# A change to a kernel

A Trainium2 kernel in Tile for eight cores. Each change is traced through the code before it is run; then its result is given, and at the end why.

## The inputs

From the reference program:

~~~python
D_MODEL = 1024
BATCH = 1
SEQ = 256
DEPTH = 2
GRID_W = 64
Q_BLOCK = 128
HEAD_DIM = 64
ROPE_THETA = 10000.0
EPS = 1e-6
NEG_INF = -1e30
A_HEADS = 8
A_KV_HEADS = 2
B_HEADS = 8
B_BRANCHES = ((128, 1), (512, 4), (2048, 16))
NUM_BUCKETS = 32
REL_MAX_DISTANCE = 1024
C_HEADS = 16
C_Q_RANK = 256
C_KV_RANK = 128
C_NOPE_DIM = 64
C_ROPE_DIM = 32
C_V_DIM = 64
D_FF = 4 * D_MODEL
A_Q_W = A_HEADS * HEAD_DIM
A_KV_W = A_KV_HEADS * HEAD_DIM
B_W = B_HEADS * HEAD_DIM
AB_IN_W = A_Q_W + 2 * A_KV_W + 3 * B_W
AB_OUT_IN = A_Q_W + B_W
C_DOWN_W = C_Q_RANK + C_KV_RANK + C_ROPE_DIM
C_QK_DIM = C_NOPE_DIM + C_ROPE_DIM
C_OUT_IN = C_HEADS * C_V_DIM
N_EVEN = (DEPTH + 1) // 2
N_ODD = DEPTH // 2
kernel_name = "hybrid_gqa_dilated_mla_encoder"
_drawn_inputs = setup_float32
def setup_float32(seed: int = 0) -> dict:
    key = jax.random.key(0)
    ks = jax.random.split(key, 20)
    f32 = jnp.float32
    def w(k, shape, fan_in):
        return jax.random.normal(k, shape, f32) * (fan_in ** -0.5)
    def g(k, shape):
        return 1.0 + 0.02 * jax.random.normal(k, shape, f32)
    return {
        "x": jax.random.normal(ks[0], (BATCH, SEQ, D_MODEL), f32),
        "norm_mix_g": g(ks[1], (DEPTH, D_MODEL)),
        "norm_mlp_g": g(ks[2], (DEPTH, D_MODEL)),
        "ab_w_in": w(ks[3], (N_EVEN, D_MODEL, AB_IN_W), D_MODEL),
        "a_q_norm_g": g(ks[4], (N_EVEN, HEAD_DIM)),
        "a_k_norm_g": g(ks[5], (N_EVEN, HEAD_DIM)),
        "ab_w_out": w(ks[6], (N_EVEN, AB_OUT_IN, D_MODEL), AB_OUT_IN),
        "rel_bias": 0.2 * jax.random.normal(ks[7], (NUM_BUCKETS, B_HEADS), f32),
        "c_w_down": w(ks[8], (N_ODD, D_MODEL, C_DOWN_W), D_MODEL),
        "c_q_norm_g": g(ks[9], (N_ODD, C_Q_RANK)),
        "c_kv_norm_g": g(ks[10], (N_ODD, C_KV_RANK)),
        "c_w_uq": w(ks[11], (N_ODD, C_Q_RANK, C_HEADS * C_QK_DIM), C_Q_RANK),
        "c_w_ukv": w(ks[12], (N_ODD, C_KV_RANK, C_HEADS * (C_NOPE_DIM + C_V_DIM)), C_KV_RANK),
        "c_w_out": w(ks[13], (N_ODD, C_OUT_IN, D_MODEL), C_OUT_IN),
        "mlp_w1": w(ks[14], (DEPTH, D_MODEL, D_FF), D_MODEL),
        "mlp_w2": w(ks[15], (DEPTH, D_FF, D_MODEL), D_FF),
        "final_norm_g": g(ks[16], (D_MODEL,)),
    }
def setup_float32(seed=0):
    import zlib
    import numpy as np
    out = dict(_drawn_inputs(seed))
    spreads = {}
    factors = {'norm_mix_g': 7.994,
     'a_q_norm_g': 8.0,
     'a_k_norm_g': 8.0,
     'c_q_norm_g': 8.0,
     'c_kv_norm_g': 8.0,
     'final_norm_g': 2.841}
    for name, (base, spread) in spreads.items():
        noise = np.random.default_rng([zlib.crc32(name.encode()), seed]).standard_normal(out[name].shape)
        drawn = base * np.exp(spread * noise) if base else spread * noise
        out[name] = __import__('jax').numpy.asarray(drawn.astype(out[name].dtype))
    for name, factor in factors.items():
        out[name] = (out[name] * factor).astype(out[name].dtype)
    return out
def setup_inputs():
    return {k: jnp.asarray(v).astype(jnp.bfloat16) for k, v in setup_float32(0).items()}
~~~

## The kernel

This version passes the check below.

~~~python
import contextlib
import math
import numpy as np
import ml_dtypes
import concourse.bass as bass
from concourse import mybir
BF = mybir.dt.bfloat16
F32 = mybir.dt.float32
FH = mybir.dt.float16
AF = mybir.ActivationFunctionType
OP = mybir.AluOpType
AX = mybir.AxisListType
EPS = 1e-6
C8 = ("core_a", "core_b", "hbm")
def input_shard_spec():
    return {
        "rel_bias": (None, C8),
        "c_w_uq": (None, None, C8),
        "c_w_ukv": (None, None, C8),
        "mlp_w1": (None, None, C8),
        "mlp_w2": (None, C8, None),
    }
def _t5_bucket(off):
    nb, max_exact = 16, 8
    n = np.abs(off)
    nf = np.maximum(n, 1).astype(np.float32)
    large = max_exact + (
        np.log(nf / np.float32(max_exact)).astype(np.float32)
        / np.float32(math.log(1024 / max_exact))
        * np.float32(nb - max_exact)
    ).astype(np.int32)
    large = np.minimum(large, nb - 1)
    return np.where(off > 0, nb, 0) + np.where(n < max_exact, n, large)
def _bf(a):
    return np.asarray(a, np.float32).astype(ml_dtypes.bfloat16)
def _angles(pos, dim):
    inv = (np.float32(10000.0) ** (-np.arange(0, dim, 2, dtype=np.float32) / np.float32(dim))).astype(np.float32)
    return pos.astype(np.float32)[:, None] * inv[None, :]
def _tables():
    off = np.arange(-256, 256)
    cnt = np.zeros(512)
    for w, d in ((128, 1), (512, 4), (2048, 16)):
        side = w // (2 * d) * d
        cnt += (np.abs(off) <= side) & (off % d == 0)
    oh = np.zeros((34, 512), np.float32)
    oh[_t5_bucket(off), np.arange(512)] = 1.0
    lc = np.where(cnt > 0, np.log(np.maximum(cnt, 1)), -1e30).astype(np.float32)
    hi = _bf(lc).astype(np.float32)
    oh[32] = hi
    oh[33] = np.where(cnt > 0, lc - hi, 0)
    pos = np.arange(256)
    ang = np.concatenate([_angles(pos // 64, 32), _angles(pos % 64, 32)], -1)
    c, s = np.cos(ang), np.sin(ang)
    ropea = np.stack([c, -s, s], 1).reshape(2, 128, 3, 32).transpose(1, 2, 0, 3)
    angc = _angles(pos, 32)
    cc, sc = np.cos(angc).T, np.sin(angc).T
    cos32 = np.concatenate([cc, cc], 0)
    sin32 = np.concatenate([-sc, sc], 0)
    sl = np.float32(96**-0.5)
    qtab = np.concatenate([np.full((64, 256), sl), cos32 * sl, sin32 * sl], 0)
    ktab = np.zeros((128, 8, 2, 32), np.float32)
    for r in range(8):
        tok = np.concatenate([16 * r + np.arange(16), 128 + 16 * r + np.arange(16)])
        for b in (64, 96):
            ktab[b : b + 32, r, 0] = cos32[:, tok]
            ktab[b : b + 32, r, 1] = sin32[:, tok]
    p = np.arange(128)
    sel = np.zeros((128, 2, 32), np.float32)
    sel[p, 0, p % 16] = 1
    sel[p, 1, 16 + p % 16] = 1
    blk = (p[:, None] // 4 == p[None, :] // 4).astype(np.float32)
    perm = np.zeros((128, 128), np.float32)
    perm[p, (p % 32) * 4 + p // 32] = 1
    mask = (p[:, None] // 4 == np.arange(32)[None, :]).astype(np.float32)
    mask2 = (p[:, None] % 32 == np.arange(32)[None, :]).astype(np.float32)
    selx = np.zeros((128, 2, 4, 128), np.float32)
    for t in range(2):
        for j in range(4):
            selx[p, t, j, t * 64 + (p % 16) * 4 + j] = 1
    cb = np.concatenate([np.eye(128), np.ones((128, 128)), sel.reshape(128, 64)], 1)
    return dict(
        oh=_bf(oh[:, ::-1]),
        ropea=np.ascontiguousarray(ropea, np.float32).reshape(128, 192),
        qtab=np.ascontiguousarray(qtab, np.float32),
        ktab=np.ascontiguousarray(ktab, np.float32).reshape(128, 512),
        cb=_bf(cb),
        fc=np.concatenate([blk, mask, mask2], 1),
        selx=_bf(np.concatenate([selx.reshape(128, 1024), perm], 1)),
    )
def kernel(tc, ins, outs):
    nc = tc.nc
    T = _tables()
    dram = {k: nc.inline_tensor(v, name=f"tab_{k}") for k, v in T.items()}
    out = outs[0]
    groups = [list(range(8))]
    scr = nc.dram_tensor("bias_scr", [1, 512], F32)
    with contextlib.ExitStack() as st:
        cp = st.enter_context(tc.sbuf_pool(name="consts", bufs=1))
        sb = st.enter_context(tc.sbuf_pool(name="work", bufs=1))
        ps = st.enter_context(tc.psum_pool(name="ps", bufs=7))
        pw = st.enter_context(tc.psum_pool(name="pw", bufs=1))
        def bank(dt=F32):
            n = 512 if dt == F32 else 1024
            return ps.tile([128, n], dt, tag="bank", name="bank")
        ET = mybir.EngineType
        st.enter_context(tc.manual_schedule(engines={ET.PE, ET.Activation, ET.DVE, ET.Pool, ET.SP}))
        MM = nc.tensor.matmul
        TT = nc.vector.tensor_tensor
        ACT = nc.scalar.activation
        D = nc.sync.dma_start
        D2 = nc.scalar.dma_start
        zt = cp.tile([128, 512], BF, name="zt")
        nc.vector.memset(zt[:], 0.0)
        rb = cp.tile([34, 1], BF, name="rb")
        nc.vector.memset(rb[32:34, :], 1.0)
        osc = cp.tile([128, 3, 128], BF, name="osc")
        for i, n in enumerate((1024, 256, 128)):
            nc.gpsimd.memset(osc[:, i, :], 1.0 / n)
        o1024, o256, o128 = osc[:, 0, :], osc[:, 1, :], osc[:, 2, :]
        epst = cp.tile([128, 1], F32, name="epst")
        nc.vector.memset(epst[:], EPS)
        x = ins["x"][0]
        xs = cp.tile([128, 2, 1024], BF, name="xs")
        xr = x.rearrange("(t p) d -> p t d", p=128)
        D(out=xs[:, 0, :], in_=xr[:, 0, :])
        grow = cp.tile([35, 128], BF, name="grow")
        cb = cp.tile([128, 320], BF, name="cb")
        D2(out=cb[:], in_=dram["cb"][:, :])
        D2(out=grow[0:16], in_=ins["norm_mix_g"][:, :].rearrange("l (k p) -> (l k) p", p=128))
        ident, ones, sel = cb[:, 0:128], cb[:, 128:256], cb[:, 256:320]
        D(out=xs[:, 1, :], in_=xr[:, 1, :])
        pid = nc.sync.partition_id()
        oh = cp.tile([34, 512], BF, name="oh")
        D2(out=oh[:], in_=dram["oh"][:, :])
        D2(out=rb[0:32], in_=ins["rel_bias"][:, :])
        nc.scalar.preload_act_table_set("natural_log_exp_and_others")
        win = cp.tile([128, 8, 384], BF, name="win")
        wsrc = ins["ab_w_in"][0].rearrange("(k p) c -> p k c", p=128)
        kvg = (pid // 4) * 64
        woff = (pid * 64, 512 + kvg, 768 + pid * 64, 1280 + pid * 64, 640 + kvg, 1792 + pid * 64)
        def load_win(j):
            D(out=win[:, :, j * 64 : j * 64 + 64], in_=wsrc[:, :, bass.ds(woff[j], 64)])
        for j in range(4):
            load_win(j)
        wbank = pw.tile([128, 512], F32, name="wbank")
        def warm(n, cols=512):
            for _ in range(n):
                MM(wbank[:, 0:cols], zt[:, 0:128], zt[:, 0:cols], start=True, stop=True)
        warm(6)
        xT = cp.tile([128, 8, 256], FH, name="xT")
        xL = cp.tile([128, 8, 256], FH, name="xL")
        gmf = cp.tile([128, 35], F32, name="gmf")
        ptb = [bank(BF)[:, 0:512].rearrange("p (k q) -> p k q", k=2) for _ in range(4)]
        def xtr(k, t):
            nc.tensor.transpose(ptb[k // 2][:, k % 2, t * 128 : t * 128 + 128], xs[:, t, k * 128 : k * 128 + 128], ident)
        for k in range(6):
            xtr(k, 0)
        pg = bank(BF)
        nc.tensor.transpose(pg[:, 0:16], grow[0:16], ident[0:16, 0:16])
        nc.scalar.copy(gmf[:, 0:16], pg[:, 0:16])
        for k in range(2):
            xtr(k, 1)
        for k in range(6, 8):
            xtr(k, 0)
        for k in range(2, 4):
            xtr(k, 1)
        pvr = bank()
        for i in range(4):
            MM(pvr[:, i : i + 1], oh[:].rearrange("b (p i) -> b i p", i=4)[:, i], rb[:], start=(i == 0), stop=(i == 3), skip_group_check=True)
        for k in range(4, 8):
            xtr(k, 1)
        vec = sb.tile([128, 4], F32, name="vec")
        ssx = sb.tile([128, 2], F32, name="ssx")
        junk = sb.tile([128, 2, 1024], BF, name="junk")
        for t in range(2):
            nc.vector.tensor_tensor_reduce(junk[:, t, :], xs[:, t, :], xs[:, t, :], 1.0, 0.0, OP.mult, OP.add, ssx[:, t : t + 1])
        nc.vector.tensor_copy(vec[:], pvr[:, 0:4])
        for b in range(4):
            for k in (2 * b, 2 * b + 1):
                ACT(xT[:, k, :], ptb[b][:, k % 2, :], AF.Copy, scale=gmf[:, k : k + 1])
            for k in (2 * b, 2 * b + 1):
                nc.vector.scalar_tensor_tensor(xL[:, k, :], ptb[b][:, k % 2, :], gmf[:, k : k + 1], xT[:, k, :], OP.mult, OP.subtract)
        xo = cp.tile([32, 1024], BF, name="xo")
        gqk = cp.tile([128, 2, 64], BF, name="gqk")
        D(out=gqk[:, 0, :], in_=ins["a_q_norm_g"][0:1, :].to_broadcast([128, 64]))
        D(out=gqk[:, 1, :], in_=ins["a_k_norm_g"][0:1, :].to_broadcast([128, 64]))
        ropea = cp.tile([128, 3, 2, 32], F32, name="ropea")
        D(out=ropea[:], in_=dram["ropea"][:, :].rearrange("p (c t d) -> p c t d", t=2, c=3))
        for j in range(4, 6):
            load_win(j)
        D(out=scr[:, :].rearrange("o (p i) -> (o p) i", i=4), in_=vec[:])
        for t in range(2):
            D(out=xo[16 * t : 16 * t + 16], in_=x[bass.ds(pid * 16 + 128 * t, 16), :])
        D(out=grow[16:32], in_=ins["norm_mlp_g"][:, :].rearrange("l (k p) -> (l k) p", p=128))
        D(out=grow[32:34], in_=ins["c_q_norm_g"][0].rearrange("(k p) -> k p", p=128))
        D(out=grow[34:35], in_=ins["c_kv_norm_g"][0:1, :])
        idf = cp.tile([128, 128], F32, name="idf")
        nc.gpsimd.tensor_copy(idf[:], ident)
        ch = cp.tile([128, 128], FH, name="ch")
        nc.gpsimd.tensor_copy(ch[:], ident)
        bias = cp.tile([128, 2, 256], F32, name="bias")
        identh = ch[:]
        wo = [cp.tile([128, 8, 1024], BF, name=f"wo{l}") for l in range(2)]
        wos = ins["ab_w_out"][0]
        w1 = [cp.tile([128, 8, 512], BF, name=f"w1_{l}") for l in range(2)]
        w2 = [cp.tile([128, 4, 1024], BF, name=f"w2_{l}") for l in range(2)]
        def gate(dst, src):
            nc.scalar.copy(dst, src)
        def load_w1(l, q):
            D(out=w1[l][:, 2 * q : 2 * q + 2], in_=ins["mlp_w1"][l].rearrange("(k p) c -> p k c", p=128)[:, 2 * q : 2 * q + 2])
        def load_w2(l, q):
            D(out=w2[l][:, q : q + 1], in_=ins["mlp_w2"][l].rearrange("(k p) c -> p k c", p=128)[:, q : q + 1])
        def load_wo2(rs):
            for r_ in rs:
                D(out=wo[1][:, r_, :], in_=ins["c_w_out"][0][128 * r_ : 128 * r_ + 128, :])
        def load_wo1(rs):
            src = wos.rearrange("(h r p) c -> r h p c", h=2, r=8)
            for r_ in rs:
                D(out=wo[0][:, r_, :], in_=src[r_])
        orec = [cp.tile([128, 256], FH, name=f"orec{l}") for l in range(2)]
        hT = [[cp.tile([128, 8, 32 * n], FH, name=f"hT{l}{h}") for h, n in enumerate((1, 1, 2, 2, 2))] for l in range(2)]
        rcv = [[cp.tile([128, 1024], BF, name=f"rcv{l}{t}") for t in range(2)] for l in range(2)]
        callc = cp.tile([128, 8, 96], FH, name="callc")
        callk = cp.tile([128, 8, 32], FH, name="callk")
        callr = cp.tile([128, 8, 64], FH, name="callr")
        fin = cp.tile([128, 8, 256], BF, name="fin")
        shared = [*orec, *hT[0], *hT[1], *rcv[0], *rcv[1], callc, callk, callr, fin]
        cc = st.enter_context(
            tc.collective(replica_groups=groups, shared_outs=[t[:] for t in shared], sems=26)
        )
        semit = iter(cc.sems)
        def gather(dst, src):
            s = next(semit)
            i = cc.remote_dma_broadcast_einops(dst, src, remote_sem=s, repeat="R p f -> S p R f")
            cc.wait_inc(s, i, acquire=[dst])
        def a2a(dst, src, pat="R (S a) f -> S (R a) f"):
            s = next(semit)
            i = cc.remote_dma_broadcast_einops(dst, src, remote_sem=s, rearrange=pat)
            cc.wait_inc(s, i, acquire=[dst])
        load_wo1((0,))
        for t in range(2):
            D(out=bias[:, t, :], in_=bass.AP(scr, 128 * t, [[1, 128], [1, 256]]))
        load_wo1(range(1, 8))
        load_w1(0, 0)
        lnx = sb.tile([128, 2], F32, name="lnx")
        rx = sb.tile([128, 2], F32, name="rx")
        e2 = sb.tile([128, 2], F32, name="e2")
        ACT(lnx[:], ssx[:], AF.Ln, scale=1.0 / 1024, bias=epst[:])
        ACT(rx[:], lnx[:], AF.Exp, scale=-0.5)
        rt = cp.tile([128, 2, 2, 2, 64], F32, name="rt")
        for f in range(2):
            fs = slice(32 * f, 32 * f + 32)
            nc.gpsimd.tensor_mul(rt[:, 0, :, :, fs], ropea[:, 0].unsqueeze(2).to_broadcast([128, 2, 2, 32]), gqk[:, :, fs].unsqueeze(1).to_broadcast([128, 2, 2, 32]))
        for f in range(2):
            fs, fo = slice(32 * f, 32 * f + 32), slice(32 - 32 * f, 64 - 32 * f)
            nc.gpsimd.tensor_mul(rt[:, 1, :, :, fs], ropea[:, 1 + f].unsqueeze(2).to_broadcast([128, 2, 2, 32]), gqk[:, :, fo].unsqueeze(1).to_broadcast([128, 2, 2, 32]))
        nc.gpsimd.tensor_scalar(e2[:], ssx[:], EPS / 1024, EPS * EPS, OP.mult, OP.add)
        qkn = [sb.tile([128, 2, 64], F32, name=f"qknB{t}") for t in range(2)]
        qkna = sb.tile([128, 2, 2, 64], F32, name="qknA")
        vn = sb.tile([128, 2, 2, 65], FH, name="vn")
        nc.gpsimd.memset(vn[:, :, :, 64:65], 1.0)
        vn1 = sb.tile([128, 2, 2, 65], FH, name="vn1")
        nc.gpsimd.memset(vn1[:, :, :, 64:65], 1.0)
        def proj(p, cols, src, k, first, last):
            for t in range(2):
                MM(
                    p[:, t * 128 : t * 128 + 128],
                    src[:, k, t * 128 : t * 128 + 128],
                    win[:, k, cols : cols + 128],
                    start=(first and k == 0 and t == 0),
                    stop=(last and k == 7 and t == 1),
                    skip_group_check=True,
                )
        pA, pB, pV = bank(), bank(), bank()
        hiA = lambda k: proj(pA, 0, xT, k, True, False)
        hiB = lambda k: proj(pB, 128, xT, k, True, False)
        loA = lambda k: proj(pA, 0, xL, k, False, True)
        loB = lambda k: proj(pB, 128, xL, k, False, True)
        V = lambda k: proj(pV, 256, xT, k, True, True)
        for f, k in (
            (hiA, 0), (hiA, 1), (hiA, 2), (loA, 0), (hiA, 3), (loA, 1), (hiA, 4), (loA, 2), (hiA, 5), (loA, 3),
            (hiA, 6), (loA, 4), (hiB, 0), (hiB, 1), (hiA, 7), (loA, 5), (hiB, 2), (hiB, 3), (loA, 6), (hiB, 4), (loA, 7),
            (hiB, 5), (hiB, 6), (hiB, 7), *((loB, k) for k in range(8)), *((V, k) for k in range(6)),
        ):
            f(k)
        A = pA[:, 0:256].rearrange("p (t c d) -> p t c d", t=2, c=2)
        As = sb.tile([128, 2, 2, 64], F32, name="As")
        nc.scalar.copy(As[:], A)
        sqa = sb.tile([128, 4, 64], F32, name="sqa")
        Ac = As[:].rearrange("p t c d -> p (t c) d")
        ACT(sqa[:], Ac, AF.Square)
        ss = sb.tile([128, 4], F32, name="ss")
        Bv = pB[:, 0:256].rearrange("p (t c d) -> p t c d", t=2, c=2)
        ra = sb.tile([128, 2, 2, 64], F32, name="ra")
        rb_ = sb.tile([128, 2, 2, 64], F32, name="rb_")
        TT(ra[:], As[:], rt[:, 0], OP.mult)
        nc.gpsimd.tensor_mul(rb_[:, :, :, 0:32], As[:, :, :, 32:64], rt[:, 1, :, :, 0:32])
        nc.gpsimd.tensor_mul(rb_[:, :, :, 32:64], As[:, :, :, 0:32], rt[:, 1, :, :, 32:64])
        nc.vector.reduce_sum(ss[:], sqa[:], AX.X)
        TT(ra[:], ra[:], rb_[:], OP.add)
        r = sb.tile([128, 4], F32, name="r")
        for t in range(2):
            ACT(r[:, 2 * t : 2 * t + 2], ss[:, 2 * t : 2 * t + 2], AF.Ln, scale=1.0 / 64, bias=e2[:, t : t + 1])
        nc.vector.tensor_scalar_mul(qkn[0][:], Bv[:, 0], rx[:, 0:1])
        ACT(r[:], r[:], AF.Exp, scale=-0.5)
        ACT(qkn[1][:], Bv[:, 1], AF.Copy, scale=rx[:, 1:2])
        TT(qkna[:], ra[:], r[:].rearrange("p (t c) -> p t c", t=2).unsqueeze(3).to_broadcast([128, 2, 2, 64]), OP.mult)
        qkT = [sb.tile([128, 2, 256], F32, name=f"qkT{h}") for h in range(2)]
        for h in (1, 0):
            hs = slice(64 * h, 64 * h + 64)
            for c in range(2):
                pT = bank()
                for t in range(2):
                    nc.tensor.transpose(pT[hs, t * 128 : t * 128 + 128], (qkna[:, t, c] if h == 0 else qkn[t][:, c]), idf)
                if c == 0:
                    nc.vector.tensor_scalar_mul(qkT[h][hs, 0, :], pT[hs, 0:256], 0.125)
                else:
                    nc.scalar.copy(qkT[h][hs, 1, :], pT[hs, 0:256])
        for k in range(6, 8):
            V(k)
        for t in range(2):
            ACT(vn[:, t, :, 0:64], pV[:, t * 128 : t * 128 + 128].rearrange("p (h d) -> p h d", h=2), AF.Copy, scale=rx[:, t : t + 1])
        qtab = cp.tile([128, 256], F32, name="qtab")
        nc.gpsimd.memset(qtab[0:64], 96**-0.5)
        uq = cp.tile([128, 2, 2, 96], BF, name="uq")
        ukv = cp.tile([128, 2, 2, 64], BF, name="ukv")
        ktab = cp.tile([128, 2, 32], F32, name="ktab")
        fc = cp.tile([128, 192], F32, name="fc")
        blk, mask, mask2 = fc[:, 0:128], fc[:, 128:160], fc[:, 160:192]
        selx = cp.tile([128, 9, 128], BF, name="selx")
        gf = cp.tile([128, 256], BF, name="gf")
        cd = cp.tile([128, 8, 512], BF, name="cd")
        def load_small():
            D(out=ktab[64:128], in_=dram["ktab"][64:128, :].rearrange("p (r c t) -> p r c t", r=8, c=2)[:, bass.ds(pid, 1)].rearrange("p r c t -> p (r c) t"))
            D(out=ukv[:], in_=ins["c_w_ukv"][0].rearrange("p (h c d) -> p h c d", h=2, c=2))
            for k in range(2):
                D(out=uq[:, k, :, 0:96], in_=ins["c_w_uq"][0][128 * k : 128 * k + 128].rearrange("p (h c) -> p h c", h=2))
            D(out=qtab[64:128], in_=dram["qtab"][64:128, :])
        def load_mask():
            D(out=fc[:], in_=dram["fc"][:, :])
            D(out=gf[:], in_=bass.AP(ins["final_norm_g"], 0, [[0, 32], [256, 4], [1, 256]]))
        def load_selx():
            D(out=selx[:], in_=dram["selx"][:, :].rearrange("p (i m) -> p i m", i=9))
        def load_cd():
            cs = ins["c_w_down"][0].rearrange("(k p) c -> p k c", p=128)
            for q in range(2):
                D(out=cd[:, 4 * q : 4 * q + 4, 0:416], in_=cs[:, 4 * q : 4 * q + 4])
        ph = {}
        gmp = sb.tile([128, 8], F32, name="gmp")
        for a, b, n in ((0, 0, 1), (1, 2, 2), (3, 6, 2), (5, 1, 1), (6, 4, 2)):
            nc.gpsimd.tensor_copy(gmp[:, a : a + n], gmf[:, 8 + b : 8 + b + n])
        r20 = sb.tile([128, 32], F32, name="r20")
        r20g = sb.tile([128, 8, 32], F32, name="r20g")
        pieces = ((0,), (1,), (2, 3), (4, 5), (6, 7))
        order = (0, 2, 3, 6, 7, 1, 4, 5)
        pos = {k: i for i, k in enumerate(order)}
        bks = (slice(0, 5), slice(5, 8))
        def phv(l, b):
            return ph[l][b][:, 0 : 32 * (bks[b].stop - bks[b].start)].rearrange("p (k t) -> p k t", t=32)
        def residual(l):
            ph[l] = [bank(), bank()]
            for b in range(2):
                if l == 1:
                    MM(phv(l, b), identh, h2[:, bks[b]], start=True, stop=False, skip_group_check=True)
                else:
                    for i, k in enumerate(order[bks[b]]):
                        MM(phv(l, b)[:, i], xo[:, k * 128 : k * 128 + 128], ident[0:32, 0:32], start=(i == 0), stop=False, skip_group_check=True)
        def attention(l, qt, kt_, vt):
            units = [(0, 1 - l), (1, 1 - l), (0, l), (1, l)]
            S, P, PT = {}, {}, {}
            nm = sb.tile([128, 4], F32, name=f"nm{l}")
            ls = sb.tile([128, 4, 1], F32, name=f"ls{l}")
            o = sb.tile([128, 2, 128], FH, name=f"o{l}")
            for u in units:
                t, h = u
                if l == 1 and h == 0:
                    S[u] = S1[t]
                    continue
                S[u] = bank()
                MM(S[u][:, 0:256], qt(h)[:, t * 128 : t * 128 + 128], kt_(h), start=True, stop=True)
            lg = {}
            def rmax(i):
                t, h = u = units[i]
                n = nm[:, i : i + 1]
                if l == 0 and h == 1:
                    lg[u] = sb.tile([128, 256], F32, name=f"lg{t}")
                    nc.vector.tensor_tensor_reduce(lg[u][:], S[u][:, 0:256], bias[:, t, ::-1], -1.0, 3.0e38, OP.add, OP.min, n)
                else:
                    nc.vector.reduce_max(n, S[u][:, 0:256], AX.X, negate=True)
            def expn(i):
                t, h = u = units[i]
                P[u] = sb.tile([128, 256], FH, name=f"P{l}{t}{h}")
                n = nm[:, i : i + 1]
                if u in lg:
                    ACT(P[u][:], lg[u][:], AF.Exp, bias=n, scale=-1.0)
                else:
                    ACT(P[u][:], S[u][:, 0:256], AF.Exp, bias=n)
            def trans(i, eng):
                u = units[i]
                pP = bank(FH)
                for kt in range(2):
                    nc.tensor.transpose(pP[:, kt * 128 : kt * 128 + 128], P[u][:, kt * 128 : kt * 128 + 128], identh)
                PT[u] = sb.tile([128, 256], FH, name=f"PT{l}{u[0]}{u[1]}")
                if eng is nc.scalar:
                    eng.copy(PT[u][:], pP[:, 0:256])
                else:
                    eng.tensor_copy(PT[u][:], pP[:, 0:256])
            def pvm(i, po):
                t, h = u = units[i]
                for kt in range(2):
                    c = t * 65
                    MM(po[:, c : c + 65], PT[u][:, kt * 128 : kt * 128 + 128], vt(h, kt), start=(kt == 0), stop=(kt == 1))
            po = [bank(), bank()]
            for i in range(4):
                rmax(i)
            for i in range(4):
                expn(i)
            if l == 1:
                warm(2)
            trans(0, nc.vector)
            trans(1, nc.vector)
            trans(2, nc.vector)
            pvm(0, po[0])
            trans(3, nc.vector)
            pvm(1, po[0])
            pvm(2, po[1])
            pvm(3, po[1])
            residual(l)
            if l == 0:
                pg2 = bank(BF)
                nc.tensor.transpose(pg2[:, 0:35], grow[:], ident[0:35, 0:35])
            warm(4 if l == 0 else 5)
            ov_ = o[:].rearrange("p t (h d) -> p t h d", h=2)
            for i in range(2):
                h = units[2 * i][1]
                pov = po[i][:, 0:130].rearrange("p (t d) -> p t d", t=2)
                nc.vector.reciprocal(ls[:, 2 * i : 2 * i + 2], pov[:, :, 64:65])
                TT(ov_[:, :, h], pov[:, :, 0:64], ls[:, 2 * i : 2 * i + 2].to_broadcast([128, 2, 64]), OP.mult)
            if l == 0:
                nc.vector.tensor_copy(gmf[:, 16:35], pg2[:, 16:35])
                gate(w1[0][0:1, 2, 0:1], o[0:1, 0, 64:65])
                for q in range(1, 3):
                    load_w1(0, q)
            else:
                gate(w1[1][0:1, 2, 0:1], o[0:1, 0, 0:1])
                load_w1(1, 1)
                load_w1(1, 2)
            a2a(orec[l][:], o[:].rearrange("p t d -> p (t d)"))
        def outproj(l):
            oTo = sb.tile([128, 2, 8, 16], FH, name=f"oTo{l}")
            po = bank(FH)
            for t in range(2):
                nc.tensor.transpose(po[:, t * 128 : t * 128 + 128], orec[l][:, t * 128 : t * 128 + 128], identh)
            warm(2)
            nc.vector.tensor_copy(oTo[:].rearrange("p t r a -> p (t r a)"), po[:, 0:256])
            hg = sb.tile([128, 8, 32], FH, name=f"hg{l}")
            for i, ks in enumerate(pieces):
                n, b = len(ks), i % 2
                p0 = pos[ks[0]] - bks[b].start
                for j, k in enumerate(ks):
                    for rr in range(8):
                        MM(phv(l, b)[:, p0 + j], wo[l][:, rr, k * 128 : k * 128 + 128], oTo[:, :, rr, :], start=False, stop=(rr == 7), skip_group_check=True)
                kk = slice(ks[0], ks[0] + n)
                g = gmf[:, 16 + 8 * l + ks[0] : 16 + 8 * l + ks[0] + n].unsqueeze(2).to_broadcast([128, n, 32])
                TT(hg[:, kk], phv(l, b)[:, p0 : p0 + n], g, OP.mult)
                gather(hT[l][i][:], hg[:, kk].rearrange("p k t -> p (k t)"))
                if i == 3:
                    if l == 0:
                        gate(w1[0][0:1, 6, 0:1], hg[0:1, 5, 0:1])
                        load_w1(0, 3)
                        for q in range(4):
                            load_w2(0, q)
                        load_small()
                        load_cd()
                    else:
                        gate(w1[1][0:1, 6, 0:1], hg[0:1, 5, 0:1])
                        load_w1(1, 3)
                        load_mask()
                        for q in range(4):
                            load_w2(1, q)
                        load_selx()
            if l == 1:
                for b in range(2):
                    nc.scalar.copy(h3[:, bks[b]], phv(l, b))
            sq = sb.tile([128, 8, 32], BF, name=f"sqh{l}")
            for b in range(2):
                ACT(sq[:, bks[b]], phv(l, b), AF.Square)
            return sq
        def mlp(l, sq, side, side2):
            aT = sb.tile([128, 4, 256], BF, name=f"aT{l}")
            pa = [bank() for _ in range(4)]
            for i, ks in enumerate(pieces):
                hv = hT[l][i][:].rearrange("p r (k t a) -> p k t r a", t=2, a=16)
                for f in range(4):
                    for j, k in enumerate(ks):
                        MM(pa[f][:, 0:256], w1[l][:, k, f * 128 : f * 128 + 128], hv[:, j], start=(k == 0), stop=(k == 7))
            for f in range(4):
                rl = sb.tile([128, 256], F32, name=f"rl{l}{f}")
                ACT(rl[:], pa[f][:, 0:256], AF.Relu)
                TT(aT[:, f, :], rl[:], rl[:], OP.mult)
            side()
            p3 = bank()
            for k in range(8):
                MM(p3[:, 0:32], ones, sq[:, k, :], start=(k == 0), stop=(k == 7))
            ms = sb.tile([128, 32], F32, name=f"ms{l}")
            nc.vector.tensor_scalar(ms[:], p3[:, 0:32], 1.0 / 1024, EPS, OP.mult, OP.add)
            hi_ = sb.tile([128, 8, 32], F32, name=f"hi{l}") if l == 0 else None
            for b in range(2 if l == 0 else 0):
                TT(hi_[:, bks[b]], phv(l, b), ms[:].unsqueeze(1).to_broadcast([128, bks[b].stop - bks[b].start, 32]), OP.mult)
            if l == 0:
                nc.vector.reciprocal(r20[:], ms[:])
                TT(r20g[:], r20[:].unsqueeze(1).to_broadcast([128, 8, 32]), gmp[:].unsqueeze(2).to_broadcast([128, 8, 32]), OP.mult)
            side2(ms)
            part = [sb.tile([128, 1024], BF, name=f"part{l}{t}") for t in range(2)]
            for t, half in ((0, None), (1, 0), (1, 1)):
                if t == 0:
                    cols = [(0, 512), (512, 512)]
                else:
                    cols = [(0, 320), (320, 320)] if half == 0 else [(640, 192), (832, 192)]
                pp = [bank() for _ in cols]
                for f in range(4):
                    for (c, w), p in zip(cols, pp):
                        MM(p[:, 0:w], aT[:, f, t * 128 : t * 128 + 128], w2[l][:, f, c : c + w], start=(f == 0), stop=(f == 3))
                nc.vector.tensor_copy(part[t][:, cols[0][0] : sum(cols[0])], pp[0][:, 0 : cols[0][1]])
                nc.scalar.copy(part[t][:, cols[1][0] : sum(cols[1])], pp[1][:, 0 : cols[1][1]])
                sl = slice(cols[0][0], sum(cols[1]))
                a2a(rcv[l][t][:, sl], part[t][:, sl])
                if l == 0 and half == 1:
                    gate(wo[1][0:1, 0, 0:1], part[1][0:1, 1023:1024])
                    load_wo2(range(3))
            return hi_, ms
        attention(
            0,
            lambda h: qkT[h][64 * h : 64 * h + 64, 0, :],
            lambda h: qkT[h][64 * h : 64 * h + 64, 1, :],
            lambda h, kt: vn[:, kt, h, :],
        )
        sq = outproj(0)
        P = nc.gpsimd.tensor_copy
        def side0():
            P(cd[:, :, 416:448], cd[:, :, 384:416])
            for o in (448, 480):
                P(cd[:, :, o : o + 16], cd[:, :, 400:416])
                P(cd[:, :, o + 16 : o + 32], cd[:, :, 384:400])
        hi0, ms0 = mlp(0, sq, lambda: None, lambda ms: None)
        side0()
        uqx = cp.tile([128, 2, 2, 128], FH, name="uqx")
        ukx = cp.tile([128, 2, 2, 64], FH, name="ukx")
        for c in range(2):
            nc.gpsimd.tensor_mul(ukx[:, c], ukv[:, :, c, :], gmf[:, 34:35].unsqueeze(2).to_broadcast([128, 2, 64]))
        for j in range(2):
            for a, b, n in ((0, 0, 96), (96, 80, 16), (112, 64, 16)):
                ACT(uqx[:, j, :, a : a + n], uq[:, j, :, b : b + n], AF.Copy, scale=gmf[:, 32 + j : 33 + j])
        p2v = [bank()[:, 0:128].rearrange("p (k t) -> p k t", k=8) for _ in range(2)]
        h2 = sb.tile([128, 8, 32], FH, name="h2")
        hx = sb.tile([128, 8, 32], FH, name="hx")
        sq2 = sb.tile([128, 8, 32], BF, name="sq2")
        for t in range(2):
            MM(p2v[t], idf, hi0[:, :, t * 16 : t * 16 + 16], start=True, stop=False, skip_group_check=True)
        for t in range(2):
            ts = slice(t * 16, t * 16 + 16)
            for k in range(8):
                MM(p2v[t][:, pos[k], :], rcv[0][t][:, k * 128 : k * 128 + 128], sel[:, 0:16], start=False, stop=(k == 7), skip_group_check=True)
            warm(2)
            TT(hx[:, :, ts], p2v[t], r20g[:, :, ts], OP.mult)
            TT(h2[:, :, ts], p2v[t], r20[:, ts].unsqueeze(1).to_broadcast([128, 8, 16]), OP.mult)
            ACT(sq2[:, :, ts], h2[:, :, ts], AF.Square)
        pc, pk2 = bank(), bank()
        pcv = pc[:, 0:96].rearrange("p (b t) -> p b t", b=3)
        pk2v = pk2[:, 0:64].rearrange("p (b t) -> p b t", b=2)
        for b in range(3):
            for k in range(8):
                MM(pcv[:, b, :], cd[:, k, b * 128 : b * 128 + 128], hx[:, pos[k], :], start=(k == 0), stop=(k == 7))
        p3 = bank()
        for k in range(8):
            MM(p3[:, 0:32], o1024, sq2[:, k, :], start=(k == 0), stop=(k == 7))
        sqc = sb.tile([128, 3, 32], BF, name="sqc")
        raw = sb.tile([128, 3, 32], FH, name="raw")
        rx1 = sb.tile([128, 32], F32, name="rx1")
        ACT(sqc[:], pcv[:, 0:3, :], AF.Square)
        nc.scalar.copy(raw[:], pcv)
        gather(callc[:], raw[:].rearrange("p b t -> p (b t)"))
        ACT(rx1[64:128], p3[64:128, 0:32], AF.Ln, bias=epst[64:128])
        ACT(rx1[64:128], rx1[64:128], AF.Exp, scale=-0.5)
        def kmm(b):
            for k in range(8):
                MM(pk2v[64:128, b, :], cd[:, k, 384 + b * 64 : 448 + b * 64], hx[:, pos[k], :], start=(k == 0), stop=(k == 7))
        kmm(0)
        kmm(1)
        p4 = bank()
        MM(p4[:, 0:32], o256, sqc[:, 0, :], start=True, stop=False)
        MM(p4[:, 0:32], o256, sqc[:, 1, :], start=False, stop=True)
        MM(p4[:, 32:64], o128, sqc[:, 2, :], start=True, stop=True)
        warm(2)
        kr = sb.tile([128, 2, 32], F32, name="kr")
        krn = sb.tile([128, 32], FH, name="krn")
        rcl = sb.tile([128, 2, 32], F32, name="rcl")
        rcs = sb.tile([128, 2, 32], FH, name="rcs")
        e2h = sb.tile([128, 32], F32, name="e2h")
        nc.vector.tensor_scalar(e2h[:], p3[:, 0:32], EPS, EPS * EPS, OP.mult, OP.add)
        TT(rcl[:], p4[:, 0:64].rearrange("p (b t) -> p b t", b=2), e2h[:].unsqueeze(1).to_broadcast([128, 2, 32]), OP.add)
        ACT(rcl[:], rcl[:], AF.Ln)
        ACT(rcs[:], rcl[:], AF.Exp, scale=-0.5)
        TT(kr[64:128], pk2v[64:128], ktab[64:128], OP.mult)
        TT(kr[64:128, 0, :], kr[64:128, 0, :], kr[64:128, 1, :], OP.add)
        TT(krn[64:128], kr[64:128, 0, :], rx1[64:128], OP.mult)
        gather(callk[64:128], krn[64:128])
        gather(callr[:], rcs[:].rearrange("p b t -> p (b t)"))
        gate(wo[1][0:1, 3, 0:1], rcs[0:1, 0, 0:1])
        load_wo2(range(3, 8))
        load_w1(1, 0)
        cv = callc[:].rearrange("p r (b t a) -> p b t r a", b=3, t=2)
        rv = callr[:].rearrange("p r (b t a) -> p b t r a", b=2, t=2)
        kv_ = callk[:].rearrange("p r (t a) -> p t r a", t=2)
        tra = lambda ap: ap.rearrange("p (t r a) -> p t r a", t=2, r=8)
        ckv = sb.tile([128, 2, 8, 16], FH, name="ckv")
        qT = sb.tile([128, 2, 256], FH, name="qT")
        kT = sb.tile([128, 2, 256], FH, name="kT")
        qs = sb.tile([128, 2, 256], FH, name="qs")
        ks_ = sb.tile([64, 2, 256], FH, name="ks")
        for t in range(2):
            nc.gpsimd.tensor_copy(kT[64:128, :, t * 128 : t * 128 + 128].rearrange("p h (r a) -> p h r a", r=8), kv_[64:128, t].unsqueeze(1).to_broadcast([64, 2, 8, 16]))
        nc.gpsimd.tensor_mul(ckv[:], cv[:, 2], rv[:, 1])
        S1 = {}
        for h in range(2):
            pq = bank()
            for j in range(2):
                MM(pq[:, 0:256], uqx[:, j, h, :], cv[:, j], start=(j == 0), stop=(j == 1))
            TT(qs[:, h, :], pq[:, 0:256], qtab[:], OP.mult)
        for h in range(2):
            pk = bank()
            MM(pk[0:64, 0:256], ukx[:, 0, h, :], cv[:, 2], start=True, stop=True)
            nc.scalar.copy(ks_[:, h, :], pk[0:64, 0:256])
        warm(2)
        for h in range(2):
            TT(tra(kT[0:64, h, :]), tra(ks_[:, h, :]), rv[0:64, 1], OP.mult)
            TT(tra(qT[:, h, :]), tra(qs[:, h, :]), rv[:, 0], OP.mult)
        for t in range(2):
            S1[t] = bank()
            MM(S1[t][:, 0:256], qT[:, 0, t * 128 : t * 128 + 128], kT[:, 0, :], start=True, stop=True)
        pvv = bank()
        for t in range(2):
            MM(pvv[:, t * 128 : t * 128 + 128], ckv[:, t].rearrange("p r a -> p (r a)"), ukx[:, 1].rearrange("p h d -> p (h d)"), start=(t == 0), stop=(t == 1), skip_group_check=True)
        nc.scalar.copy(vn1[:, :, :, 0:64], pvv[:, 0:256].rearrange("p (t h d) -> p t h d", t=2, h=2))
        attention(
            1,
            lambda h: qT[:, h, :],
            lambda h: kT[:, h, :],
            lambda h, kt: vn1[:, kt, h, :],
        )
        h3n = sb.tile([128, 256], F32, name="h3n")
        h3 = sb.tile([128, 8, 32], FH, name="h3")
        mo = sb.tile([128, 1], F32, name="mo")
        sq = outproj(1)
        msn = sb.tile([128, 1], F32, name="msn")
        grn = sb.tile([128, 256], F32, name="grn")
        hin = [sb.tile([128, 256], BF, name=f"hin{i}") for i in range(2)]
        def natural():
            hn = bank()
            for j in range(4):
                for d in range(2):
                    MM(hn[32 * j : 32 * j + 32, d * 128 : d * 128 + 128], h3[:, pos[2 * j + d], :], identh, start=True, stop=True, skip_group_check=True)
            nc.scalar.copy(h3n[:], hn[:, 0:256])
        def side1(ms):
            mj = sb.tile([128, 2, 32], F32, name="mj")
            nc.vector.tensor_tensor_reduce(mj[:, 0], ms[:], mask2[:], 1.0, 0.0, OP.mult, OP.add, mo[:])
            nc.vector.tensor_tensor_reduce(mj[:, 1], ms[:], mask[:], 1.0, 0.0, OP.mult, OP.add, msn[:])
            nc.vector.tensor_scalar_mul(hin[0][:], h3n[:], mo[:])
            nc.vector.reciprocal(msn[:], msn[:])
            nc.vector.scalar_tensor_tensor(hin[1][:], h3n[:], mo[:], hin[0][:], OP.mult, OP.subtract)
            nc.vector.tensor_scalar_mul(grn[:], gf[:], msn[:])
        mlp(1, sq, natural, side1)
        pf = [bank(), bank()]
        ssf = sb.tile([128, 1], F32, name="ssf")
        jk = sb.tile([128, 256], BF, name="jk")
        pfg = sb.tile([128, 256], F32, name="pfg")
        rf = sb.tile([128, 1], F32, name="rf")
        ofin = sb.tile([128, 256], BF, name="ofin")
        tp = [slice(0, 64), slice(64, 128)]
        def permm(t):
            for i in range(2):
                MM(pf[t][tp[t], 0:256], selx[:, 8, tp[t]], hin[i][:], start=(i == 0), stop=False, skip_group_check=True)
        def selm(t, lo, hi):
            for j in range(4):
                a, b = max(lo, 256 * j), min(hi, 256 * j + 256)
                if a < b:
                    MM(
                        pf[t][tp[t], a - 256 * j : b - 256 * j],
                        selx[:, 4 * t + j, tp[t]],
                        rcv[1][t][:, a:b],
                        start=False,
                        stop=(b == 1024),
                        skip_group_check=True,
                    )
        def fin_a(t):
            p = tp[t]
            ACT(jk[p], pf[t][p, 0:256], AF.Square, scale=msn[p], accum_out=ssf[p])
            TT(pfg[p], pf[t][p, 0:256], grn[p], OP.mult)
        pz = {}
        def fin_b(t):
            p = tp[t]
            pz[t] = bank()
            MM(pz[t][p, 0:1], blk[p, p], ssf[p], start=True, stop=True)
            ACT(rf[p], pz[t][p, 0:1], AF.Ln, scale=1.0 / 1024, bias=epst[p])
        def fin_c(t):
            p = tp[t]
            ACT(rf[p], rf[p], AF.Exp, scale=-0.5)
            nc.vector.tensor_scalar_mul(ofin[p], pfg[p], rf[p])
            for i in (2 * t, 2 * t + 1):
                gather(fin[32 * i : 32 * i + 32], ofin[32 * i : 32 * i + 32])
        permm(0)
        selm(0, 0, 1024)
        fin_a(0)
        permm(1)
        selm(1, 0, 640)
        fin_b(0)
        fin_c(0)
        selm(1, 640, 1024)
        fin_a(1)
        fin_b(1)
        fin_c(1)
        ov = out[0].rearrange("s (j c) -> (s j) c", j=4).rearrange("(t r m) c -> t m r c", t=2, r=8)
        hs = [slice(32 * i, 32 * i + 32) for i in range(4)]
        for i in range(4):
            (D, D, D, D2)[i](out=ov[i // 2, hs[i % 2]], in_=fin[hs[i]])
~~~

## The check

Each version is built for the chip and then run in the instruction-level simulator with its race detector on. The run must end, and the outputs must be finite and agree with the reference within bounds. A version can fail by a data race, a semaphore race, a deadlock, NaN or inf, wrong values, a read of memory that it has not written, or a refusal by the build. The simulator fills memory that was never written with NaN and refuses most reads of bytes that still belong to an earlier tile. Tile gives a tile its slot at its first write; tiles of one tag take their slots in the order in which the code first writes them, while other ready work may be reordered; a deadlock over slots is found when the kernel is built.

## Change 1, to the kernel above

~~~diff
--- before.py
+++ after.py
@@ -365,7 +365,7 @@
                 else:
                     for i, k in enumerate(order[bks[b]]):
                         MM(phv(l, b)[:, i], xo[:, k * 128 : k * 128 + 128], ident[0:32, 0:32], start=(i == 0), stop=False, skip_group_check=True)
-        def attention(l, qt, kt_, vt):
+        def attention(l, score, vt):
             units = [(0, 1 - l), (1, 1 - l), (0, l), (1, l)]
             S, P, PT = {}, {}, {}
             nm = sb.tile([128, 4], F32, name=f"nm{l}")
@@ -377,7 +377,7 @@
                     S[u] = S1[t]
                     continue
                 S[u] = bank()
-                MM(S[u][:, 0:256], qt(h)[:, t * 128 : t * 128 + 128], kt_(h), start=True, stop=True)
+                score(S[u], t, h)
             lg = {}
             def rmax(i):
                 t, h = u = units[i]
@@ -531,8 +531,7 @@
             return hi_, ms
         attention(
             0,
-            lambda h: qkT[h][64 * h : 64 * h + 64, 0, :],
-            lambda h: qkT[h][64 * h : 64 * h + 64, 1, :],
+            lambda p, t, h: MM(p[:, 0:256], qkT[h][64 * h : 64 * h + 64, 0, t * 128 : t * 128 + 128], qkT[h][64 * h : 64 * h + 64, 1, :], start=True, stop=True),
             lambda h, kt: vn[:, kt, h, :],
         )
         sq = outproj(0)
@@ -576,36 +575,34 @@
             MM(p3[:, 0:32], o1024, sq2[:, k, :], start=(k == 0), stop=(k == 7))
         sqc = sb.tile([128, 3, 32], BF, name="sqc")
         raw = sb.tile([128, 3, 32], FH, name="raw")
-        rx1 = sb.tile([128, 32], F32, name="rx1")
         ACT(sqc[:], pcv[:, 0:3, :], AF.Square)
         nc.scalar.copy(raw[:], pcv)
         gather(callc[:], raw[:].rearrange("p b t -> p (b t)"))
-        ACT(rx1[64:128], p3[64:128, 0:32], AF.Ln, bias=epst[64:128])
-        ACT(rx1[64:128], rx1[64:128], AF.Exp, scale=-0.5)
         def kmm(b):
             for k in range(8):
                 MM(pk2v[64:128, b, :], cd[:, k, 384 + b * 64 : 448 + b * 64], hx[:, pos[k], :], start=(k == 0), stop=(k == 7))
         kmm(0)
-        kmm(1)
         p4 = bank()
         MM(p4[:, 0:32], o256, sqc[:, 0, :], start=True, stop=False)
         MM(p4[:, 0:32], o256, sqc[:, 1, :], start=False, stop=True)
         MM(p4[:, 32:64], o128, sqc[:, 2, :], start=True, stop=True)
+        kmm(1)
         warm(2)
         kr = sb.tile([128, 2, 32], F32, name="kr")
         krn = sb.tile([128, 32], FH, name="krn")
-        rcl = sb.tile([128, 2, 32], F32, name="rcl")
-        rcs = sb.tile([128, 2, 32], FH, name="rcs")
+        rcl = sb.tile([128, 3, 32], F32, name="rcl")
+        rcs = sb.tile([128, 3, 32], FH, name="rcs")
         e2h = sb.tile([128, 32], F32, name="e2h")
         nc.vector.tensor_scalar(e2h[:], p3[:, 0:32], EPS, EPS * EPS, OP.mult, OP.add)
-        TT(rcl[:], p4[:, 0:64].rearrange("p (b t) -> p b t", b=2), e2h[:].unsqueeze(1).to_broadcast([128, 2, 32]), OP.add)
+        nc.vector.tensor_scalar_add(rcl[:, 2], p3[:, 0:32], EPS)
+        TT(rcl[:, 0:2], p4[:, 0:64].rearrange("p (b t) -> p b t", b=2), e2h[:].unsqueeze(1).to_broadcast([128, 2, 32]), OP.add)
         ACT(rcl[:], rcl[:], AF.Ln)
         ACT(rcs[:], rcl[:], AF.Exp, scale=-0.5)
+        gather(callr[:], rcs[:, 0:2].rearrange("p b t -> p (b t)"))
         TT(kr[64:128], pk2v[64:128], ktab[64:128], OP.mult)
         TT(kr[64:128, 0, :], kr[64:128, 0, :], kr[64:128, 1, :], OP.add)
-        TT(krn[64:128], kr[64:128, 0, :], rx1[64:128], OP.mult)
+        TT(krn[64:128], kr[64:128, 0, :], rcs[64:128, 2], OP.mult)
         gather(callk[64:128], krn[64:128])
-        gather(callr[:], rcs[:].rearrange("p b t -> p (b t)"))
         gate(wo[1][0:1, 3, 0:1], rcs[0:1, 0, 0:1])
         load_wo2(range(3, 8))
         load_w1(1, 0)
@@ -615,13 +612,15 @@
         tra = lambda ap: ap.rearrange("p (t r a) -> p t r a", t=2, r=8)
         ckv = sb.tile([128, 2, 8, 16], FH, name="ckv")
         qT = sb.tile([128, 2, 256], FH, name="qT")
-        kT = sb.tile([128, 2, 256], FH, name="kT")
+        kT = sb.tile([64, 2, 256], FH, name="kT")
         qs = sb.tile([128, 2, 256], FH, name="qs")
         ks_ = sb.tile([64, 2, 256], FH, name="ks")
-        for t in range(2):
-            nc.gpsimd.tensor_copy(kT[64:128, :, t * 128 : t * 128 + 128].rearrange("p h (r a) -> p h r a", r=8), kv_[64:128, t].unsqueeze(1).to_broadcast([64, 2, 8, 16]))
         nc.gpsimd.tensor_mul(ckv[:], cv[:, 2], rv[:, 1])
         S1 = {}
+        def score1(p, t, h):
+            ts = slice(t * 128, t * 128 + 128)
+            MM(p[:, 0:256], qT[64:128, h, ts], kv_[64:128], start=True, stop=False)
+            MM(p[:, 0:256], qT[0:64, h, ts], kT[:, h, :], start=False, stop=True)
         for h in range(2):
             pq = bank()
             for j in range(2):
@@ -633,19 +632,18 @@
             nc.scalar.copy(ks_[:, h, :], pk[0:64, 0:256])
         warm(2)
         for h in range(2):
-            TT(tra(kT[0:64, h, :]), tra(ks_[:, h, :]), rv[0:64, 1], OP.mult)
+            TT(tra(kT[:, h, :]), tra(ks_[:, h, :]), rv[0:64, 1], OP.mult)
             TT(tra(qT[:, h, :]), tra(qs[:, h, :]), rv[:, 0], OP.mult)
         for t in range(2):
             S1[t] = bank()
-            MM(S1[t][:, 0:256], qT[:, 0, t * 128 : t * 128 + 128], kT[:, 0, :], start=True, stop=True)
+            score1(S1[t], t, 0)
         pvv = bank()
         for t in range(2):
             MM(pvv[:, t * 128 : t * 128 + 128], ckv[:, t].rearrange("p r a -> p (r a)"), ukx[:, 1].rearrange("p h d -> p (h d)"), start=(t == 0), stop=(t == 1), skip_group_check=True)
         nc.scalar.copy(vn1[:, :, :, 0:64], pvv[:, 0:256].rearrange("p (t h d) -> p t h d", t=2, h=2))
         attention(
             1,
-            lambda h: qT[:, h, :],
-            lambda h: kT[:, h, :],
+            score1,
             lambda h, kt: vn1[:, kt, h, :],
         )
         h3n = sb.tile([128, 256], F32, name="h3n")
~~~

### Trace

1. The hunks in order.
 - `attention` takes `score` in place of `qt, kt_`, and the score matmul becomes `score(S[u], t, h)`. It touches the PSUM "bank" tiles.
 - The layer 0 call passes a lambda with one matmul over `qkT`.
 - `rx1` and its two activations go. `kmm(1)` moves behind the three `p4` matmuls.
 - `rcl` and `rcs` grow to [128, 3, 32]. Slot 2 takes `p3 + EPS`.
 - `gather(callr...)` moves ahead of `gather(callk...)`, and `krn` multiplies by `rcs[64:128, 2]`.
 - `kT` shrinks to [64, 2, 256], and the two Pool copies into `kT[64:128]` go.
 - `score1` issues two matmuls per score tile, one over partitions 64-127 and one over 0-63. It serves `S1[t]` and the layer 1 call.

2. Layer 0 call. For u=(0,1) the old code gave `qkT[1][64:128, 0, :]` sliced 0:128 against `qkT[1][64:128, 1, :]`. The lambda indexes `0, t * 128 : t * 128 + 128` directly, which gives the same bytes. For h=0 the operands are partitions 0-63. The four units each get their own `bank()`, as before, so no bank receives both halves. The pool's allocation order is unchanged, which closes this hunk.

3. Does `rcs[64:128, 2]` hold what `rx1` held? `tensor_scalar_add(rcl[:, 2], p3[:, 0:32], EPS)` writes mean + 1e-6 on all partitions. `ACT(rcl[:], rcl[:], AF.Ln)` and `ACT(rcs[:], rcl[:], AF.Exp, scale=-0.5)` turn that into (mean + eps)^-0.5, the same function as Ln with bias eps. The result is now fp16, of order one, about 2^-11 relative error, and `krn` was already fp16. All three slots of `rcl` have a writer: slot 2 by this line, 0:2 by the TT. The finding is equal values to rounding.

4. New operands on VectorE: `p3` is one PSUM input and the output is SBUF. `kr[64:128, 0, :]` and `rcs[64:128, 2]` both start at partition 64, the same quadrant. `p4` against `e2h` is one PSUM and one SBUF input. These are legal.

5. Does `kmm(1)` after `p4` disturb an accumulation? `pk2` and `p4` are different bank tiles. `kmm(0)` writes columns 0:32 of `pk2` at partitions 64-127, complete at k=7. `kmm(1)` starts its own columns 32:64; its start clears bits, not data, so the finished columns stand. `TT(kr[64:128], pk2v[64:128], ...)` reads both afterwards under Tile's tracked dependency. No fault follows.

6. Gather order. `semit` hands out one semaphore per call. The exchange gives `callr` the index that `callk` had, and every core runs the same code, so sender and receiver agree. The total number of calls is unchanged against `sems=26`. The source `rcs[:, 0:2]` is 64 contiguous elements per partition, matching `callr` [128, 8, 64]. The gate line still reads `rcs[0:1, 0, 0:1]`, which is written.

7. Shrunken `kT`. `TT(tra(kT[:, h, :]), tra(ks_[:, h, :]), rv[0:64, 1], OP.mult)` fills 64 partitions for both h. No remaining line names `kT[64:128]`. The rope half is now read from `kv_[64:128]`, a view of `callk` on partitions that the gather fills and acquires. Its shape is [64, 2, 8, 16], 256 columns in (t r a) order. That matches the key order of `tra(kT)`, so both matmuls add terms for the same key. Nobody writes `callk[0:64]`, and nobody reads it.

8. Is the sum right arithmetically? Old: one contraction of 128 rows. New: rows 64-127 with `start=True, stop=False`, then rows 0-63 with `start=False, stop=True`. The stationary and moving operands share start partition 64 in the first and 0 in the second. The second finds the bits of columns 0:256 set and adds. If the writes are sequential, the score equals the old one.

9. Are the writes sequential? The first matmul's operands start at partition 64 with K=64, so it is in row groups 64-127. The second's start at partition 0, row groups 0-63. Both write `p[:, 0:256]`, 128 partitions, one bank. The Trainium skill on TensorE says that the row tile follows the start partition of the operands in SBUF, and that matmuls on different row groups run concurrently, with starts about 4 ns apart.

10. What the memory allows: the PSUM page of the Trainium skill says different row tiles may not access the same PSUM bank at the same time, that software has to synchronise them, and that two such writes to one bank × quadrant raise a collision at four or more columns. Here there are 256 columns in all four quadrants.

11. Does a wait separate the pair? First trip, `S1[0]`: the first matmul waits for `callk`'s arrival and for `qT[:, 0]`. The second needs `kT[:, 0]` and the same `qT`. On VectorE `kT[:, 0]` is written before `qT[:, 0]`, so by the time the first can go the second's operands are there too. Its dependency on the first is a write after a write on one engine, and Tile leaves such a pair of TensorE instructions in queue order with no semaphore; row tiles are the named exception to that being enough. `start`/`stop` flags carry no wait. The second can therefore start while the first streams 256 columns.

12. A middle trip, `S1[1]`: a fresh bank, the same pair back to back. The last, `score(S[(1, 1)], 1, 1)` from `attention(1, ...)`, uses `qT[.., 1, ..]` and `kT[:, 1]`, written before `qT[:, 1]`; the same two row tiles meet in one bank. All four score tiles of layer 1 have the pair.

13. Could an earlier line also mix row tiles in one bank? In `residual(0)`, `xo` matmuls use rows 0-31 and later `outproj` adds 128-row matmuls to the same banks. Between them stand the `orec` exchange, the transposes and the copy into `oTo`, which the 128-row matmuls wait for. `fin_b` gives rows 0-63 and 64-127 separate `pz` tiles. Neither has two partial row tiles meeting unseparated, so step 9's pair is new.

14. Weighing: values, shapes, writers and gather counts close in steps 2 to 8. What remains is step 11: two TensorE writes from row tiles 64 and 0 into one bank and all its quadrants, with nothing between them, on every schedule. The forecast is that the race detector reports a PSUM conflict between the two matmuls of `score1`, first at `S1[0]`; the remaining doubt is whether it models row tiles.

Verdict before the run: it fails with a data race (chance of passing: 20 in 100).

### Result

The version failed with a data race.

~~~text
concourse.bass_interp.WorkerRaceCondition: Worker process crashed during simulation: 1 (exit code 1), 2 (exit code 1), 3 (exit code 1), 4 (exit code 1), 5 (exit code 1), 6 (exit code 1), 7 (exit code 1)
Worker 1 raised bass_rust.PsumBankConflict: PSUM bank conflict (core 0): PE WRITE(bank_870) and the earlier PE WRITE(bank_870) both use PSUM bank 6, partitions 0-31, and nothing orders them: the earlier instruction is PE instruction #714 and engine PE is only synchronized with PE instructions through #706. PSUM collision: two Tensor Engine matmuls from different row tiles (stationary operands at SBUF partitions 64 and 0, tiling mode 64x128) write the same PSUM bank quadrant (partitions 0-127 and 0-127) without ordering. The PE array runs different row tiles of one tiling mode concurrently; on  [cut]
Prior Instruction I-871 :  PE Matmult wait:S[DMAHOSTGEN0_88]>=64 out=[dt.float32@bank_870_set:[[512, 128], [1, 256]]] in=[dt.float16@callk_238_set+16384:[[256, 64], [16, 2], [32, 8], [1, 16]], dt.float16@qT_845_set+32768:[[512, 64], [1, 128]]] start_tensor_calc=True stop_tensor_calc=False tile_size=(64, 128) tile_position=(64, 0) ldweights=False  layer=timed_kernel
Current Instruction I-872 :  PE Matmult out=[dt.float32@bank_870_set:[[512, 128], [1, 256]]] in=[dt.float16@kT_846_set:[[512, 64], [1, 256]], dt.float16@qT_845_set:[[512, 64], [1, 128]]] start_tensor_calc=False stop_tensor_calc=True tile_size=(64, 128) tile_position=(0, 0) ldweights=False  update:S[PE_88]+=4 layer=timed_kernel
Prior Instruction Traceback:
File "kernel.py", line 639, in kernel
score1(S1[t], t, 0)
File "kernel.py", line 622, in score1
MM(p[:, 0:256], qT[64:128, h, ts], kv_[64:128], start=True, stop=False)
~~~

## Trying a fix

Steps 9 to 12 found it. The message names `bank_870`, the first `S1` tile: I-871 reads `callk` and `qT` from partition 64, I-872 `kT` and `qT` from partition 0, both in mode 64x128. A repair can put both writes on one row tile or order them; two zero-padded 128-row contractions do the former.

~~~diff
--- before.py
+++ after.py
@@ -591,4 +591,5 @@
         kr = sb.tile([128, 2, 32], F32, name="kr")
         krn = sb.tile([128, 32], FH, name="krn")
+        nc.gpsimd.memset(krn[0:64], 0.0)
         rcl = sb.tile([128, 3, 32], F32, name="rcl")
         rcs = sb.tile([128, 3, 32], FH, name="rcs")
@@ -603,5 +604,5 @@
         TT(kr[64:128, 0, :], kr[64:128, 0, :], kr[64:128, 1, :], OP.add)
         TT(krn[64:128], kr[64:128, 0, :], rcs[64:128, 2], OP.mult)
-        gather(callk[64:128], krn[64:128])
+        gather(callk[:], krn[:])
         gate(wo[1][0:1, 3, 0:1], rcs[0:1, 0, 0:1])
         load_wo2(range(3, 8))
@@ -613,5 +614,6 @@
         ckv = sb.tile([128, 2, 8, 16], FH, name="ckv")
         qT = sb.tile([128, 2, 256], FH, name="qT")
-        kT = sb.tile([64, 2, 256], FH, name="kT")
+        kT = sb.tile([128, 2, 256], FH, name="kT")
+        nc.gpsimd.memset(kT[64:128], 0.0)
         qs = sb.tile([128, 2, 256], FH, name="qs")
         ks_ = sb.tile([64, 2, 256], FH, name="ks")
@@ -620,6 +622,6 @@
         def score1(p, t, h):
             ts = slice(t * 128, t * 128 + 128)
-            MM(p[:, 0:256], qT[64:128, h, ts], kv_[64:128], start=True, stop=False)
-            MM(p[:, 0:256], qT[0:64, h, ts], kT[:, h, :], start=False, stop=True)
+            MM(p[:, 0:256], qT[:, h, ts], kv_, start=True, stop=False)
+            MM(p[:, 0:256], qT[:, h, ts], kT[:, h, :], start=False, stop=True)
         for h in range(2):
             pq = bank()
@@ -633,5 +635,5 @@
         warm(2)
         for h in range(2):
-            TT(tra(kT[:, h, :]), tra(ks_[:, h, :]), rv[0:64, 1], OP.mult)
+            TT(tra(kT[0:64, h, :]), tra(ks_[:, h, :]), rv[0:64, 1], OP.mult)
             TT(tra(qT[:, h, :]), tra(qs[:, h, :]), rv[:, 0], OP.mult)
         for t in range(2):
~~~

Both score matmuls now contract all 128 rows, so they share one row tile and queue order suffices. The zeros in `krn[0:64]`, carried by the gather into `callk[0:64]`, and in `kT[64:128]` cancel the other half, and every row read has a writer. `kT` takes the same bytes per partition as before, and the number of semaphores stays. The remaining risk is the widened `callk` gather, which has the form of `callr`, or a second fault hidden until now, such as the fp16 `rcs` factor. Chance of passing: 88 in 100.

The patched version was refused by the build.

~~~text
(Matmult: I-374)Source Kernel "test_kernel:timed_kernel"File "kernel.py",line 314 [INTERNAL_ERROR] [NCC_IBIR151] PSUM partition on transpose matrix multiplication outputs must be 0, got partition 64 instead! - Please open a support ticket at https:/issues/new. You may also be able to obtain more information using the 'XLA_IR_DEBUG' and 'XLA_HLO_DEBUG' environment variables.
~~~

### A second try, on top of the first

The first try's conflict is not reported again; the run shows another refusal, which neither the change nor that patch wrote. Line 314 is, by count, `nc.tensor.transpose(pT[hs, ...], ..., idf)`. The loop `for h in (1, 0)` takes h=1 first, where `hs` is 64:128, so the output starts at PSUM partition 64; the build wants 0 for this float32 transpose. The line also stands in the kernel printed as passing, and the message does not tell why it is refused only now. A repair can keep `qkT[1]` on partitions 64-127 without the transpose mode. A plain matmul by `idf` gives the same product, in the form that `natural` uses at partitions 32, 64 and 96. The other transposes, in `xtr`, `pg`, `trans`, `pg2` and `outproj`, write from partition 0.

~~~diff
--- before.py
+++ after.py
@@ -312,5 +312,5 @@
                 pT = bank()
                 for t in range(2):
-                    nc.tensor.transpose(pT[hs, t * 128 : t * 128 + 128], (qkna[:, t, c] if h == 0 else qkn[t][:, c]), idf)
+                    MM(pT[hs, t * 128 : t * 128 + 128], (qkna[:, t, c] if h == 0 else qkn[t][:, c]), idf[:], start=True, stop=True, skip_group_check=True)
                 if c == 0:
                     nc.vector.tensor_scalar_mul(qkT[h][hs, 0, :], pT[hs, 0:256], 0.125)
~~~

The 128x64 stationary operand times `idf` lands as 64x128 at partition 0 or 64, and no instruction in transpose mode names partition 64 any more. The second t's `start=True` clears bits, not data, so the first t's columns stand. fp32 operands through `MM` already occur with `idf` and `hi0`. Both row spans are 128, so no new row tile appears. The risks are rounding in the fp32 matmul and a further refusal behind this one. Chance of passing: 77 in 100.

The patched version passed the check.

The run confirms the pair of patches: `score1` passes with both matmuls over 128 rows, which cures the conflict, and the matmul by `idf` is accepted at partition 64. It was not run on a chip. No run tested a hunk alone. Given up: contraction over only the 64 rows that carry data, the 64-partition `callk` gather, which now also carries zeros, and transpose mode in `qkT`. The Pool copies stay gone; no further place needs mending.

## Why change 1 failed

The deciding rule is the one that the message and the Trainium skill's PSUM page share: different row tiles may not write one bank quadrant at once, and software must order them. Before the change each layer 1 score was one matmul over 128 rows, and each layer 0 score is one over 64 rows before and after it, so no score tile had a second writer from another row tile.

The second fault has another rule, which the build states for the float32 transpose of line 314: this matmul in transpose mode must have its output at PSUM partition 0. A plain matmul by an identity gives the same product outside that mode. The runs do not show why the unchanged transpose is refused here, although it also stands in the first kernel, which passes.

A chip would be harmed by the row-tile pair too: the PSUM page measured error 1004 for such writes at four or more columns, and `score1` writes far more.

The trace in hindsight. The forecast was right, and by the right cause. Steps 9 to 11 decided it, and they hold. The result settles the doubt left in step 14: the detector does model row tiles. Step 14's place, `S1[0]`, is the instance reported: I-872 reads `qT` from its first column, and the offset of 32768 in I-871 is 64 partitions of 512 elements, so neither has the 128 columns that `t` = 1 would add. The value checks in steps 3 to 8 were not run to an output in this version. The patched version keeps the third slot of `rcs`, the order of the two gathers and the place of `kmm(1)`, so those parts stand in a passing run. The trace did not raise the transposes to partition 64, which the change leaves as they were; the build refused one of them in the first try.

To carry over. When one contraction is split into accumulating matmuls over partition ranges, compare the start partitions of their stationary operands. If they fall in different row tiles of one tiling mode and the outputs share a bank quadrant, queue order and the start/stop flags do not order the writes.
